# A change to a kernel

A Trainium2 kernel in Tile. Each change is traced through the code before it is run; then its result is given, and at the end why.

## The inputs

From the reference program:

~~~python
D_MODEL = 1024
BATCH = 1
SEQ = 256
DEPTH = 2
N_MIXERS = 2
N_MOBA = (DEPTH + 1) // 2
N_GDN = DEPTH // 2
MOBA_HEAD_DIM = 128
MOBA_HEADS = D_MODEL // MOBA_HEAD_DIM
MOBA_WIDTH = MOBA_HEADS * MOBA_HEAD_DIM
MOBA_BLOCK = 256
MOBA_TOP_K = 3
MOBA_Q_CHUNK = 64
MOBA_IN = 4 * MOBA_WIDTH
GDN_HEAD_DIM = 128
GDN_HEADS = D_MODEL // GDN_HEAD_DIM
GDN_WIDTH = GDN_HEADS * GDN_HEAD_DIM
GDN_CONV = 4
GDN_CHUNK = 64
GDN_IN = 4 * GDN_WIDTH + 2 * GDN_HEADS
DEEPNORM_ALPHA = (2.0 * DEPTH) ** 0.25
DEEPNORM_BETA = (8.0 * DEPTH) ** -0.25
LN_EPS = 1e-5
RMS_EPS = 1e-6
L2_EPS = 1e-6
ADA_INIT_SCALE = 0.1
NEG = -1e30
DEPTH_2 = 1
F32 = jnp.float32
EPS = 1e-6
MEM_LEN = 256
GRID_W = 64
CONV_W = 3
ML_HEADS = 4
ML_HEAD_DIM = 128
ML_WIDTH = ML_HEADS * ML_HEAD_DIM
ML_CHUNK = 64
NA_HEADS = 8
NA_HEAD_DIM = 64
NA_WIDTH = NA_HEADS * NA_HEAD_DIM
NA_WIN_ROWS_MAX = 8
NA_WIN_COLS = 16
XA_HEADS = 4
XA_HEAD_DIM = 128
XA_WIDTH = XA_HEADS * XA_HEAD_DIM
N_BRANCHES = 3
D_FF = 2816
def setup_inputs(seed=0):
    out = dict(first_inputs(seed))
    for name, value in second_inputs(seed + 1).items():
        if name != "x":
            out[name + "_2"] = value
    return out
def setup_inputs(seed=0):
    import zlib
    import numpy as np
    out = dict(_drawn_inputs(seed))
    spreads = {}
    factors = {'ln_g': 3.083,
     'gdn_norm_w': 25.836,
     'b_ml_igate_2': 64.0,
     'b_ml_conv_2': 21.582,
     'ml_norm_g_2': 19.131,
     'na_rpb_2': 28.637,
     'mem_norm_g_2': 8.0,
     'b_merge_gate_2': 8.0,
     'b_ffn_conv_2': 20.674,
     'ln_b': 4.091,
     'ffn_norm_g_2': 5.72}
    for name, (base, spread) in spreads.items():
        noise = np.random.default_rng([zlib.crc32(name.encode()), seed]).standard_normal(out[name].shape)
        drawn = base * np.exp(spread * noise) if base else spread * noise
        out[name] = __import__('jax').numpy.asarray(drawn.astype(out[name].dtype))
    for name, factor in factors.items():
        out[name] = (out[name] * factor).astype(out[name].dtype)
    return out
~~~

## The kernel

This version passes the check below. Parts that the changes do not touch are left out, as marked.

~~~python
import math
from contextlib import ExitStack
import concourse.bass as bass
import concourse.tile as tile
from concourse import mybir
F32 = mybir.dt.float32
F32R = mybir.dt.float32r
I32 = mybir.dt.int32
AF = mybir.ActivationFunctionType
OP = mybir.AluOpType
AX = mybir.AxisListType
PSUM = bass.MemoryType.PSUM
P = 128
D = 1024
KD = D // P
S = 256
NT = S // P
NEG = -1e30
ALPHA = 4.0 ** 0.25
RMS_EPS = 1e-6
LN_EPS = 1e-5
COLS = {}
# ... lines 23 to 30 left out
NCOLS = _n
ROWS = {}
# ... lines 33 to 40 left out
NROWS = _n
class Parts:
    def __init__(self, his, los, per):
        self.his, self.los, self.per = his, los, per
    def hi(self, k, n=1):
        o = k % self.per
        assert o + n <= self.per
        v = self.his[k // self.per][:, o : o + n]
        return v[:, 0] if n == 1 else v
    def lo(self, k, n=1):
        o = k % self.per
        v = self.los[k // self.per][:, o : o + n]
        return v[:, 0] if n == 1 else v
class Pairs(Parts):
    def __init__(self, K):
        self.K, self.his, self.los, self.per = K, {}, {}, 2
        self.there = set()
    def put(self, k, src):
        i = k // 2
        if i not in self.his:
            self.his[i], self.los[i] = self.K.pair()
        self.K.split(self.hi(k), self.lo(k), src)
        self.there.add(k)
    def need(self, i):
        return Need(lambda: {2 * i, 2 * i + 1} <= self.there)
class Ctx:
    def __init__(self, ctx, tc, a, specs):
        self.tc, self.nc, self.a = tc, tc.nc, a
        pool = lambda name, bufs, **kw: ctx.enter_context(tc.tile_pool(name=name, bufs=bufs, **kw))
        self.pool = pool("sb", 1)
        self.ps = pool("ps", 1, space=PSUM)
        self.n = 0
        self.specs, self.loaded = specs, {}
        self.n_load = self.cur = 0
        self.ring, self.sums, self.ready = [], [], set()
        self.until, self.fence = len(specs), ()
    def behind(self, *fence):
        stack = ExitStack()
        for i in fence or self.fence:
            stack.enter_context(self.tc.issue_after(i.ins))
        return stack
    def t(self, shape, tag, bufs, dt=F32):
        self.n += 1
        return self.pool.tile(shape, dt, tag=tag, bufs=bufs, name=f"{tag}_{self.n}")
    def k4(self, shape=(P, D), dt=F32):
        return self.t(list(shape), "k4", N_K4, dt)
    def raw(self, shape):
        return self.t(shape, "raw", N_RAW)
    def row(self, shape=(P, D), dt=F32):
        return self.t(list(shape), "row", N_ROW, dt)
    def k2(self, shape=(P, 512), dt=F32):
        return self.t(list(shape), "k2", N_K2, dt)
    def p2(self, shape=(P, 512), dt=F32):
        return self.t(list(shape), "p2", N_P2, dt)
    def k1(self, shape=(P, 256), dt=F32):
        return self.t(list(shape), "k1", N_K1, dt)
    def sm(self, shape, dt=F32):
        return self.t(list(shape), "sm", N_SM, dt)
    def mm(self, shape=(P, 512)):
        self.n += 1
        return self.ps.tile(list(shape), F32, tag="mm", bufs=4, name=f"mm_{self.n}")
    def at(self, shape=(P, 512)):
        self.n += 1
        return self.ps.tile(list(shape), F32, tag="at", bufs=4, name=f"at_{self.n}")
    def parts(self, n):
        mk = lambda: [self.k4([P, 4, S], F32R) for _ in range(n // 4)]
        return Parts(mk(), mk(), 4)
    def pair(self):
        b = self.k4([P, 2, 2, S], F32R)
        return b[:, 0], b[:, 1]
    def col(self, name, i=0, n=1):
        o, c = COLS[name]
        assert i + n <= c
        return self.cols[:, o + i : o + i + n]
    def bcast_row(self, name, out, queue=None):
        o, _ = ROWS[name]
        src = self.a["rows"]
        (queue or self.nc.scalar).dma_start(out, bass.AP(src.tensor, o, [[0, P], [1, out.shape[-1]]]))
    def load(self, i):
        nc = self.nc
        while self.n_load <= min(i, len(self.specs) - 1, self.until + 1):
            n = self.n_load
            shape, src, kind, _ = self.specs[n]
            if kind == "raw":
                ws = [self.t([P] + shape, ("hi", "lo")[n % 2], N_HI)]
                nc.sync.dma_start(ws[0], src)
            else:
                ring, tile = (self.ring, self.raw) if kind == "split" else (self.sums, self.k4)
                if ring:
                    self.convert_one(ring.pop())
                ring.append(n)
                k = shape[0] // 2
                ws = [tile([P, k] + shape[1:]) for _ in range(2)]
                for j, w in enumerate(ws):
                    nc.sync.dma_start(w, src[:, j * k : j * k + k])
            self.loaded[n] = ws
            self.n_load += 1
    def convert(self, i):
        for n in sorted(n for n in self.loaded if n <= min(i, self.until) and n not in self.ready):
            self.convert_one(n)
    def convert_one(self, n):
        if n in self.ready:
            return
        self.ready.add(n)
        shape, _, kind, _ = self.specs[n]
        ws = self.loaded[n]
        k = shape[0] // 2
        if kind == "split":
            out = [self.t([P] + shape, tag, N_HI, F32R) for tag in ("hi", "lo")]
            for j, w in enumerate(ws):
                sl = slice(j * k, j * k + k)
                with self.behind():
                    self.split(out[0][:, sl], out[1][:, sl], w)
        elif kind in ("sum0", "sum4"):
            k0 = int(kind[3])
            if k0 == 0:
                self.acc = self.k2([P, shape[1]])
            out = self.acc
            for j, w in enumerate(ws):
                self.weigh(out, w, k0 + j * k)
        else:
            out = self.weigh_pe([w[:, j] for w in ws for j in range(w.shape[1])])
        self.loaded[n] = out
    def unit(self, label, ahead=True):
        i = self.cur
        assert self.specs[i][3] == label, (self.specs[i][3], label)
        if ahead:
            self.load(i + AHEAD - 1)
            self.convert(i + AHEAD - 1)
            self.load(i + AHEAD)
        else:
            self.load(i)
            self.convert(i)
        self.cur += 1
        return self.loaded.pop(i)
    def fm(self, out, w, m, x, kcs, first, last):
        hi, lo = w
        for j, (kw, kx) in enumerate(kcs):
            st, en = first and j == 0, last and j == len(kcs) - 1
            wh, wl = hi[:, kw, m * P : (m + 1) * P], lo[:, kw, m * P : (m + 1) * P]
            self.nc.tensor.matmul(out, wh, x.hi(kx), start=st, stop=False)
            self.nc.tensor.matmul(out, wh, x.lo(kx), start=False, stop=False)
            self.nc.tensor.matmul(out, wl, x.hi(kx), start=False, stop=en)
    def fm2(self, out, w, x):
        for k in range(KD):
            for m in range(2):
                self.fm(out[:, m], w, m, x, [(k, k)], k == 0 and m == 0, k == KD - 1 and m == 1)
    def tm(self, out, w, c0, x, t, kcs, first, last):
        hi, lo = w
        n = out.shape[-1]
        for j, (kw, kx) in enumerate(kcs):
            st, en = first and j == 0, last and j == len(kcs) - 1
            ah, al = x.hi(kx)[:, t * P : (t + 1) * P], x.lo(kx)[:, t * P : (t + 1) * P]
            self.nc.tensor.matmul(out, ah, hi[:, kw, c0 : c0 + n], start=st, stop=False)
            self.nc.tensor.matmul(out, ah, lo[:, kw, c0 : c0 + n], start=False, stop=False)
            ins = self.nc.tensor.matmul(out, al, hi[:, kw, c0 : c0 + n], start=False, stop=en)
        return ins
# ... lines 198 to 203 left out
        def residue(c):
            nc.vector.tensor_scalar(w, v, c, None, op0=OP.mult)
            if n == 1:
                nc.vector.scalar_tensor_tensor(u, y, w, y, op0=OP.mult, op1=OP.mult)
            else:
                nc.vector.tensor_mul(u, y, y)
                nc.vector.tensor_mul(u, u, w)
# ... lines 211 to 217 left out
    def weigh(self, acc, w, k0):
        for k in range(w.shape[1]):
            c = self.cs[:, k0 + k : k0 + k + 1]
            if k0 + k == 0:
                self.nc.vector.tensor_scalar(acc, w[:, k], c, None, op0=OP.mult)
            else:
                self.nc.vector.scalar_tensor_tensor(acc, w[:, k], c, acc, op0=OP.mult, op1=OP.add)
    def weigh_pe(self, ws):
        ps = self.at([P, 256])
        for k, w in enumerate(ws):
            g = k % 4
            self.nc.tensor.matmul(ps[32 * g : 32 * g + 32], self.cs[:, k : k + 1].broadcast_to([P, 32]), w,
                                  start=k < 4, stop=k >= 4)
        acc = self.k1([P, 256])
        self.nc.scalar.activation(acc, ps, AF.Copy, scale=1.0 / 32)
        return acc
    def split(self, hi, lo, src):
        self.nc.scalar.activation(hi, src, AF.Copy)
        self.nc.vector.tensor_tensor(lo, src, hi, op=OP.subtract)
N_K4, N_ROW, N_K2, N_P2, N_K1, N_SM, N_HI, N_RAW = 12, 2, 13, 9, 22, 26, 3, 4
AHEAD = 3
URGENT = 1000
HASTE = (0, 0, 100, 200)
def block(w, c0, n=256, k0=0, kc=KD, kind="split", label=""):
    return ([kc, n], w[k0 * P : (k0 + kc) * P, c0 : c0 + n].rearrange("(k p) n -> p k n", p=P), kind, label)
ALL8 = [(k, k) for k in range(KD)]
def constants(K):
    nc = K.nc
    K.ones = K.t([P, P], "ones", 1)
    nc.vector.memset(K.ones, 1.0)
    K.ident = K.t([P, P], "ident", 1)
    nc.gpsimd.affine_select(K.ident, K.ones, pattern=[[1, P]], compare_op=OP.is_equal, fill=0.0,
                            base=0, channel_multiplier=-1)
    K.two = K.t([32, 16], "two", 1)
    nc.vector.tensor_add(K.two, K.ident[:32, 0:16], K.ident[:32, 16:32])
    K.causal = K.t([P, 3, P], "causal", 1)
# ... lines 254 to 257 left out
def token_T(K, x, t, dst):
    for k in range(KD):
        K.nc.tensor.transpose(dst[k // 4][:, k % 4, :], x[:, t, k * P : (k + 1) * P], K.ident)
def scaled_T(K, ps, h, cols, sc, sh, t0, n):
    nc = K.nc
    for j, k in enumerate(cols):
        s1 = sc[:, k : k + 1]
        hi, lo = h.hi(k)[:, t0 : t0 + n], h.lo(k)[:, t0 : t0 + n]
        if sh is None:
            nc.scalar.activation(hi, ps[:, j], AF.Copy, scale=s1)
            ins = nc.vector.scalar_tensor_tensor(lo, ps[:, j], s1, hi, op0=OP.mult, op1=OP.subtract)
        else:
            f = K.k1([P, n])
            act = nc.scalar.activation(f, ps[:, j], AF.Identity, scale=s1, bias=sh[:, k : k + 1])
            nc.vector.tensor_copy(hi, f)
            ins = nc.vector.tensor_tensor(lo, f, hi, op=OP.subtract)
    return (ins,) if sh is None else (act, ins)
def urgent(K):
    return K.tc.high_priority(offset=URGENT)
class Need:
    def __init__(self, ready=None):
        self.ready = ready
def product(mm, *args):
    *args, n = args
    for j in range(n):
        mm(*args, ALL8[j * KD // n : (j + 1) * KD // n], j == 0, j == n - 1)
        if j < n - 1:
            yield
def drive(K, lane, width, ahead=0, phases=1):
    queue, active, when, n = [], [], {}, 0
    def step(every=True):
        nonlocal n
        while queue and len(active) < width:
            active.append(queue.pop(0))
            free = [sum(when[g] == p for g in active[:-1]) for p in range(phases)]
            when[active[-1]] = free.index(min(free))
        n += 1
        with (K.tc.high_priority(offset=ahead) if ahead else ExitStack()):
            for g in list(active):
                if every or when[g] == n % phases:
                    if next(g, Need) is Need:
                        active.remove(g)
    for got in lane:
        if isinstance(got, Need):
            while (queue or active) if got.ready is None else not got.ready():
                assert queue or active
                step()
            continue
        if got:
            queue.extend(got)
        step(False)
    while queue or active:
        step()
def hasten(K, chain, ahead):
    while True:
        with K.tc.high_priority(offset=ahead):
            if next(chain, Need) is Need:
                return
        yield
def tile_split(K, labels):
    units = {}
    for u, t in ((0, 0), (1, 0), (2, 0), (0, 1), (3, 0), (1, 1), (2, 1), (3, 1)):
        if t == 0:
            units[u] = K.unit(labels[u])
        yield u, units[u], t
def out_proj(K, label, o, evac, hold, before=None):
    ps = [[K.mm() for _ in range(2)] for _ in range(NT)]
    def part(t, n, g, w):
        ins = K.tm(ps[t][n], w, 512 * n, o, t, [(0, 2 * g), (1, 2 * g + 1)], g == 0, g == 3)
        if g == 3:
            with urgent(K):
                evac(t, n, ps[t][n])
        return ins
    held = []
    for g in range(4):
        if before and g in before:
# ... lines 334 to 346 left out
    def rest(*after):
        with ExitStack() as stack:
            for i in (ins,) + after:
                stack.enter_context(K.tc.issue_after(i.ins))
            for n in range(2):
                for g, w in held:
                    part(1, n, g, w)
    return rest
def slab_specs(w, label):
    return [block(w, 0, n=D, k0=2 * g, kc=2, label=label) for g in range(4)]
def silu_c(K):
    nc = K.nc
    K.cs = K.t([P, 8], "cs", 1)
    e = K.sm([P, 8])
    nc.scalar.activation(e, K.col("c", 0, 8), AF.Tanh, scale=0.5)
    nc.vector.tensor_scalar(e, e, 0.5, 0.5, op0=OP.mult, op1=OP.add)
    nc.vector.tensor_mul(K.cs, e, K.col("c", 0, 8))
def mod_cols(K, accs):
    ps = K.at([P, len(accs), 2])
    for j, acc in enumerate(accs):
        for m in range(2):
            K.nc.tensor.matmul(ps[:, j, m : m + 1], acc[:, m * P : (m + 1) * P], K.ones[:, 0:1], start=True, stop=True)
    return ps
def mod_gate(K, gate, c, acc):
    n = acc.shape[-1]
    ps = K.at([P, n])
    K.nc.tensor.matmul(ps, K.ones, acc, start=True, stop=True)
    sl = gate[:, c : c + n]
    K.nc.vector.tensor_add(sl, sl, ps)
def ada_specs(a, layer, c, kind="raw"):
    return [block(a["ada_w"][layer], c * D + u * 256, kind=kind, label=f"ada{layer}{c}") for u in range(4)]
def ada_sums(a, layer, c, n):
    return [block(a["ada_w"][layer], c * D + 512 * n, 512, k0, 4, f"sum{k0}", f"ada{layer}{c}") for k0 in (0, 4)]
def residual_ln(K, x, t, n, y, gate, stats):
    nc = K.nc
    sl = slice(512 * n, 512 * n + 512)
    tmp = K.k2()
    nc.vector.tensor_mul(tmp, y, gate[:, sl])
    nc.vector.scalar_tensor_tensor(x[:, t, sl], x[:, t, sl], ALPHA, tmp, op0=OP.mult, op1=OP.add)
    nc.vector.bn_stats(stats[:, n], x[:, t, sl])
def ln_scale(K, stats):
    mv, v = K.sm([P, 2]), K.sm([P, 1])
    K.nc.vector.bn_aggr(mv, stats)
    K.nc.vector.tensor_scalar(v, mv[:, 1:2], LN_EPS, None, op0=OP.add)
    return mv[:, 0:1], K.rsqrt(v, 1)
def moba_specs(a):
    w = a["moba_w_in"][0]
    first = [([2, 4, 256], w[2 * P * g : 2 * P * g + 2 * P].rearrange("(k p) (j n) -> p k j n", p=P, j=4)[:, :, :, 0:256],
              "split", "moba") for g in range(4)]
    return first, [block(w, j * D + 256 * i, label=f"moba{j}") for i in range(1, 4) for j in range(4)]
def moba_first(K, w, h, g, ps):
    hi, lo = w
    for j in range(4):
        w = hi[:, :, j], lo[:, :, j]
        kcs = [(0, 2 * g), (1, 2 * g + 1)]
        for m in range(2):
            first, last = g == 0 and m == 0, g == 3 and m == 1
            if j == 2:
                K.tm(ps[j][:, m], w, 0, h, m, kcs, first, last)
            else:
                K.fm(ps[j][:, m], w, m, h, kcs, first, last)
def moba_out(K, ps, j):
    if j == 3:
        return silu_from(K, ps)
    sb = K.p2([P, 2, 256])
    K.nc.scalar.activation(sb, ps, AF.Copy)
    return sb
# ... lines 414 to 433 left out
def silu_from(K, ps):
    nc = K.nc
    shape = list(ps.shape)
    th, z = K.p2(shape), K.p2(shape)
    nc.scalar.activation(th, ps, AF.Tanh, scale=0.5)
    nc.scalar.activation(z, ps, AF.Copy, scale=0.5)
    nc.vector.scalar_tensor_tensor(z, th, 1.0, z, op0=OP.add, op1=OP.mult)
    return z
def moba_head(K, q, k, v, z, ob, i, h):
    nc = K.nc
    scale = P ** -0.5
    ps = K.at([P, 3, P])
# ... lines 446 to 448 left out
    nc.vector.scalar_tensor_tensor(s, ps, scale, K.causal, op0=OP.mult, op1=OP.add)
    mx, sm, rs = K.sm([P, 2]), K.sm([P, 2]), K.sm([P, 2])
    for t, sl in ((0, s[:, 0]), (1, s[:, 1:3].rearrange("p a b -> p (a b)"))):
        nc.vector.tensor_reduce(mx[:, t : t + 1], sl, axis=AX.X, op=OP.max, negate=True)
        nc.scalar.activation(sl, sl, AF.Exp, bias=mx[:, t : t + 1], accum_out=sm[:, t : t + 1])
    yield
    nc.vector.reciprocal(rs, sm)
    for t, sl in ((0, s[:, 0]), (1, s[:, 1:3])):
        nc.scalar.activation(sl, sl, AF.Copy, scale=rs[:, t : t + 1])
# ... lines 458 to 473 left out
    ps = [K.at([P, 4, P]) for _ in range(2)]
# ... lines 475 to 479 left out
        f, sl = K.k2([P, 4, P]), slice(t * P, t * P + P)
# ... lines 481 to 483 left out
        hi, lo = h.hi(4 * b, 4)[:, :, sl], h.lo(4 * b, 4)[:, :, sl]
        last = nc.scalar.activation(hi, f, AF.Copy), nc.vector.tensor_tensor(lo, f, hi, op=OP.subtract)
    return last
LEVELS = (1, 2, 4, 8, 16)
DIAG = [slice(32 * g, 32 * g + 32) for g in range(4)]
def gdn_constants(K):
    nc = K.nc
    K.tri = K.t([P, P], "tri", 1)
    nc.gpsimd.affine_select(K.tri, K.ones, pattern=[[1, P]], compare_op=OP.is_ge, fill=0.0,
                            base=0, channel_multiplier=-1)
    K.eye32 = K.t([P, 32], "eye32", 1)
    for g in DIAG:
        nc.vector.tensor_copy(K.eye32[g], K.ident[g, g])
def level_masks(K):
    nc = K.nc
    K.lev = K.t([P, len(LEVELS), 32], "causal", 1)
# ... lines 500 to 507 left out
        nc.gpsimd.affine_select(o, o, pattern=[[2 * s, nb], [0, s]], compare_op=OP.is_gt, fill=0.0,
                                base=s, channel_multiplier=-1)
    for g in DIAG[1:]:
        nc.gpsimd.dma_start(K.lev[g], K.lev[0:32])
def gdn_specs(a):
    w = a["gdn_w_in"][0]
    s = []
    for i in range(4):
        for j in range(3):
            s.append(block(w, j * D + 256 * i, label=f"gdn{j}"))
    return s
def softplus_parts(K, x, n):
    nc = K.nc
    e = K.sm([P, n])
    nc.scalar.activation(e, x, AF.Abs)
    nc.scalar.activation(e, e, AF.Exp, scale=-1.0)
    nc.scalar.activation(e, e, AF.Ln, bias=1.0)
    return e
def gate_weights(K, w_src):
    nc = K.nc
    raw = K.t([P, KD, 16], "gw", 2)
    nc.scalar.dma_start(raw, w_src.rearrange("(k p) n -> p k n", p=P))
    w = K.t([P, KD, 32], "gwp", 2, F32R)
    K.split(w[:, :, 0:16], w[:, :, 16:32], raw)
    return w
def gate_rows(K, w, h):
    nc = K.nc
    ps = K.at([32, S])
# ... lines 536 to 548 left out
def gdn_gates(K, w, h, res):
# ... lines 550 to 573 left out
    G = K.t([P, 16], "G", 1)
# ... lines 575 to 587 left out
        ps = K.at([P, 4, P])
# ... lines 589 to 595 left out
        nc.gpsimd.affine_select(dec, dec, pattern=[[0, 4], [1, P]], compare_op=OP.is_ge, fill=NEG,
                                base=0, channel_multiplier=-1)
# ... lines 598 to 612 left out
    th = K.p2([P, 2, S])
    nc.scalar.activation(th, c, AF.Tanh)
    nc.vector.scalar_tensor_tensor(c, th, 1.0, c, op0=OP.add, op1=OP.mult)
    return c
def bc3(x):
    return x[:, :, None].broadcast_to([P, x.shape[1], P])
def gdn_lane(K, h, o, gates, chains, zs, norm, gate, accs):
# ... lines 620 to 638 left out
    for i in range(4):
        ps = yield from proj(K, "gz", h, True, 1)
        mod_gate(K, gate, 256 * i, accs[i])
        zs[i] = gdn_z(K, ps, norm)
        yield
def transposes(K, src, n=4):
    ps = K.at([P, n, P])
    for m in range(n):
        K.nc.tensor.transpose(ps[:, m], src[:, m], K.ident)
    return ps
def gdn_pair(K, qkv, gates, zs, ob, i):
# ... lines 650 to 652 left out
    be, ege, ede = [x[:, 2 * i : 2 * i + 2].rearrange("p h t -> p (h t)") for x in (beta, eg, ed)]
# ... lines 654 to 686 left out
    ps = transposes(K, v)
# ... lines 688 to 691 left out
    ps = transposes(K, kb)
# ... lines 693 to 695 left out
    ps = K.at([P, 4, P])
    for m in range(4):
        nc.tensor.matmul(ps[:, m], k[:, m], kbT[:, m], start=True, stop=True)
    LT = K.k2([P, 4, P])
    nc.vector.tensor_mul(LT, ps, decr)
    small = [P, 4, 32]
    M = K.k1(small)
    for n, g in enumerate(DIAG):
        (act(M[g], LT[g, :, g]) if n % 2 else nc.vector.tensor_copy(M[g], LT[g, :, g]))
    R, T = K.k1(small), K.k1(small)
    def level(n):
        Mo = K.k1(small)
        nc.gpsimd.tensor_mul(Mo, M, K.lev[:, n][:, None, :].broadcast_to(small))
        return Mo
    def blocks(out, a, b):
        for m in range(4):
            for g in DIAG:
                nc.tensor.matmul(out[g, m], a[g, m], b[g, m], start=True, stop=True)
# ... lines 714 to 717 left out
    RF, TF = K.k2([P, 4, P]), K.k1([64, 4, 64])
    nc.gpsimd.memset(RF, 0.0)
    nc.gpsimd.memset(TF[0:32, :, 32:], 0.0)
    ps = K.at([P, 4, P])
# ... lines 722 to 726 left out
    for n, s in enumerate(LEVELS):
# ... lines 728 to 731 left out
        A = K.k1(small)
# ... lines 733 to 745 left out
    A = K.k1(small)
# ... lines 747 to 765 left out
    A = K.k1([P, 4, 64])
# ... lines 767 to 804 left out
    X = K.k2([P, 4, P])
# ... lines 806 to 820 left out
    ps = transposes(K, X)
# ... lines 822 to 824 left out
def gdn_z(K, ps, norm):
    nc = K.nc
    th, z = K.p2([P, 2, S]), K.p2([P, 2, S])
    nc.scalar.activation(th, ps, AF.Tanh, scale=0.5)
    nc.scalar.activation(z, ps, AF.Copy, scale=0.5)
    nc.vector.scalar_tensor_tensor(z, th, 1.0, z, op0=OP.add, op1=OP.mult)
    v = z.rearrange("p t (h n) -> p t h n", n=P)
    nc.gpsimd.tensor_mul(v, v, norm[:, None, None, :].broadcast_to([P, NT, 2, P]))
    return v
def second_constants(K):
    nc = K.nc
    K.trl = K.t([P, P], "trl", 1)
    nc.gpsimd.affine_select(K.trl, K.ones, pattern=[[-1, P]], compare_op=OP.is_ge, fill=0.0,
                            base=0, channel_multiplier=1)
def rms_scale(K, parts):
    nc = K.nc
    ss = K.sm([P, 1])
    if parts.shape[1] > 1:
        nc.vector.tensor_reduce(ss, parts, axis=AX.X, op=OP.add)
        parts = ss
    nc.vector.tensor_scalar(ss, parts, 1.0 / D, RMS_EPS, op0=OP.mult, op1=OP.add)
    return K.rsqrt(ss, 1)
def rms_diag(K, parts):
    dg = K.k1([P, P])
    K.nc.vector.tensor_scalar(dg, K.ident, rms_scale(K, parts), None, op0=OP.mult)
    return dg
def tile_T(K, x, t0, h, g):
    for b in range(2):
        ps = K.at([P, 4, P])
        for k in range(4):
            c = (4 * b + k) * P
            K.nc.tensor.transpose(ps[:, k], x[:, c : c + P], K.ident)
        scaled_T(K, ps, h, range(4 * b, 4 * b + 4), g, None, t0, P)
def mem_specs(a):
    w = a["w_mem_kv"]
    return [block(w[0], 256 * u, label="mem") for u in range(4)]
class MemKV:
    def __init__(self, K):
        self.K, self.w, self.fence = K, {}, K.fence
    def keys(self, h):
        return self.kv[h // 2][:, h % 2]
    def values(self, t, h):
        return self.kv[2 + h // 2][:, t, h % 2 * P : h % 2 * P + P]
    def prep(self):
        K, nc = self.K, self.K.nc
        self.h = K.parts(8)
        for _ in range(4):
            yield
        for t in range(NT):
            m = K.row()
            nc.scalar.dma_start(m, K.a["mem"][0][t * P : (t + 1) * P, :])
            yield
            ss = K.sm([P, 2])
            for n in range(2):
                junk = K.k2()
                with K.behind(*self.fence):
                    nc.scalar.activation(junk, m[:, 512 * n : 512 * n + 512], AF.Square, accum_out=ss[:, n : n + 1])
            nc.gpsimd.tensor_mul(m, m, rms_scale(K, ss).broadcast_to([P, D]))
            yield
            yield
            tile_T(K, m, t * P, self.h, K.col("mem_g", 0, 8))
    def take(self, u):
        if u not in self.w:
            self.w[u] = self.K.unit("mem")
        return ()
    def lane(self, u0, u1):
        K = self.K
        for u in range(u0, u1):
            if u % 2 == 0:
                t = K.k4([P, 2, 2, 256])
                self.kv = (self.kv if u else []) + [t[:, 0], t[:, 1]]
            self.take(u)
            w = self.w.pop(u)
            ps = K.at([P, 2, 256])
            for j in range(2):
                if u < 2:
                    K.fm(ps[:, j], w, j, self.h, ALL8, True, True)
                else:
                    K.tm(ps[:, j], w, 0, self.h, j, ALL8, True, True)
                if j == 0:
                    yield
            K.nc.scalar.activation(self.kv[u], ps, AF.Copy)
            yield
def proj(K, label, h, token_major=False, n=1):
    w = K.unit(label)
    ps = K.mm([P, 2, S])
    for m in range(2):
        if token_major:
            yield from product(K.tm, ps[:, m], w, 0, h, m, n)
        else:
            yield from product(K.fm, ps[:, m], w, m, h, n)
        if m == 0:
            yield
    return ps
def proj_sb(K, label, h, token_major=False):
    ps = yield from proj(K, label, h, token_major, 2)
    sb = K.p2([P, 2, S])
    K.nc.scalar.activation(sb, ps, AF.Copy)
    return sb
def softmax_T(K, s, scale):
    nc = K.nc
    mx, sm, rs = K.sm([P, 2]), K.sm([P, 2]), K.sm([P, 2])
    nc.vector.tensor_reduce(mx, s, axis=AX.X, op=OP.max, negate=True)
    if scale != 1.0:
        nc.vector.tensor_scalar(mx, mx, scale, None, op0=OP.mult)
    p = K.k2([P, NT, 256])
    for t in range(NT):
        nc.scalar.activation(p[:, t], s[:, t], AF.Exp, bias=mx[:, t : t + 1], scale=scale,
                             accum_out=sm[:, t : t + 1])
    yield
    nc.vector.reciprocal(rs, sm)
    for t in range(NT):
        nc.scalar.activation(p[:, t], p[:, t], AF.Copy, scale=rs[:, t : t + 1])
    yield
    pt = K.at([P, NT, 256])
    for kt in range(2):
        for t in range(NT):
            nc.tensor.transpose(pt[:, kt, t * P : (t + 1) * P], p[:, t, kt * P : (kt + 1) * P], K.ident)
    out = K.k2([P, 2, 256])
    nc.scalar.activation(out, pt, AF.Copy)
    yield
    return out
def xa_head(K, q, mem, h, y):
    nc = K.nc
    ps = K.at([P, NT, 256])
    for t in range(NT):
        nc.tensor.matmul(ps[:, t], q[:, t * P : (t + 1) * P], mem.keys(h), start=True, stop=True)
    p = yield from softmax_T(K, ps, P ** -0.5)
    o = K.at([P, S])
    for kt in range(2):
        nc.tensor.matmul(o, mem.values(kt, h), p[:, kt], start=kt == 0, stop=kt == 1)
    K.split(y.hi(h), y.lo(h), o)
def na_bias(K, h):
    nc = K.nc
    b = K.k2([P, 6, 64])
    src = K.a["rpb"]
    for r2 in range(2):
        nc.scalar.dma_start(b[64 * r2 : 64 * r2 + 64],
                            bass.AP(src.tensor, (h * 15 + 5 - r2) * 128, [[1, 64], [128, 6], [1, 64]]))
    for r2 in range(2):
        v = b[64 * r2 : 64 * r2 + 64]
        lo = v[:, :, 16:64]
        nc.gpsimd.affine_select(lo, lo, pattern=[[0, 6], [-1, 48]], compare_op=OP.is_ge, fill=NEG,
                                base=47 + 8, channel_multiplier=-1)
        hi = v[:, :, 0:48]
        nc.gpsimd.affine_select(hi, hi, pattern=[[0, 6], [1, 48]], compare_op=OP.is_gt, fill=NEG,
                                base=8 - 63, channel_multiplier=1)
    return b
def both(gens):
    out = [None] * len(gens)
    left = set(range(len(gens)))
    while left:
        for j in sorted(left):
            try:
                next(gens[j])
            except StopIteration as e:
                out[j] = e.value
                left.discard(j)
        if left:
            yield
    return out
def na_pair(K, q, k, v, hp, vcol, y):
    nc = K.nc
    bias = [na_bias(K, 2 * hp + j) for j in range(2)]
    ss = []
    for hh in range(2):
        sl = slice(64 * hh, 64 * hh + 64)
        ps = K.at([P, NT, 256])
        for t in range(NT):
            qh, ql = [z[sl, t * P : (t + 1) * P] for z in q]
            nc.tensor.matmul(ps[:, t], qh, k[0][sl], start=True, stop=False)
            nc.tensor.matmul(ps[:, t], qh, k[1][sl], start=False, stop=False)
            nc.tensor.matmul(ps[:, t], ql, k[0][sl], start=False, stop=True)
        s = K.k2([P, NT, 256])
        for t in range(NT):
            nc.vector.scalar_tensor_tensor(s[:, t].rearrange("p (k j) -> p k j", j=64),
                                           ps[:, t].rearrange("p (k j) -> p k j", j=64), 0.125,
                                           bias[hh][:, 2 - 2 * t : 6 - 2 * t, ::-1], op0=OP.mult, op1=OP.add)
        ss.append(softmax_T(K, s, 1.0))
    yield
    p = yield from both(ss)
    o = K.at([P, S])
    for kt in range(2):
        for hh in range(2):
            nc.tensor.matmul(o[64 * hh : 64 * hh + 64], v[:, kt, vcol + 64 * hh : vcol + 64 * hh + 64], p[hh][:, kt],
                             start=kt == 0, stop=kt == 1)
    K.split(y.hi(hp), y.lo(hp), o)
def ml_gates(K, w, h, res):
    nc = K.nc
    bc = K.t([P, 16], "mlb", 1)
    K.bcast_row("b_ig", bc[:, 0:8])
    K.bcast_row("b_fg", bc[:, 8:16])
    gt = yield from gate_rows(K, w, h)
    gv = gt.rearrange("p t (d w h) -> p t d w h", d=2, w=2)
    ig, f = K.sm([P, NT, 8]), K.sm([P, NT, 8])
    for t in range(NT):
# ... lines 1021 to 1028 left out
    ps = K.at([P, NT, 8])
    mm = nc.tensor.matmul
    mm(ps[:, 0, 0:4], K.tri, lf[:, 0, 0:4], start=True, stop=True)
    mm(ps[:, 1, 0:4], K.tri, lf[:, 1, 0:4], start=True, stop=False)
    mm(ps[:, 1, 0:4], K.ones, lf[:, 0, 0:4], start=False, stop=True)
    mm(ps[:, 1, 4:8], K.trl, lf[:, 1, 4:8], start=True, stop=True)
    mm(ps[:, 0, 4:8], K.trl, lf[:, 0, 4:8], start=True, stop=False)
    mm(ps[:, 0, 4:8], K.ones, lf[:, 1, 4:8], start=False, stop=True)
    F, b = K.t([P, NT, 8], "mlF", 1), K.t([P, NT, 8], "mlbb", 1)
    nc.vector.tensor_copy(F, ps)
# ... lines 1039 to 1058 left out
    nc.scalar.activation(nf, nf, AF.Exp, scale=-1.0)
# ... lines 1060 to 1076 left out
    th = K.k2([P, 2, S])
    nc.scalar.activation(th, c, AF.Tanh)
    nc.vector.scalar_tensor_tensor(c, th, 1.0, c, op0=OP.add, op1=OP.mult)
    return c
def ml_head(K, q, k, va, og, gates, h, y):
# ... lines 1082 to 1095 left out
    for d in range(2):
# ... lines 1097 to 1099 left out
        W = K.k2([P, 3, P])
# ... lines 1101 to 1103 left out
        nc.scalar.activation(W, W, AF.Exp, scale=-1.0)
        dg = W[:, 0:3:2]
        nc.gpsimd.affine_select(dg, dg, pattern=[[0, 2], [1 - 2 * d, P]], compare_op=OP.is_ge, fill=0.0,
                                base=0, channel_multiplier=2 * d - 1)
# ... lines 1108 to 1111 left out
        yield
    for d, W in enumerate(Ws):
        r = 4 * d + h
        ps = K.at([P, NT, 129])
        prods = ((0, ((0, 0),)), (1, ((1, 0), (2, 1)))) if d == 0 else ((0, ((0, 0), (1, 1))), (1, ((2, 1),)))
        for jt, lst in prods:
            for n, (bl, st) in enumerate(lst):
                nc.tensor.matmul(ps[:, jt], W[:, bl], va[:, st], start=n == 0, stop=n == len(lst) - 1)
        n1, n2 = K.sm([P, NT]), K.sm([P, NT])
        nc.vector.tensor_scalar(n1, ps[:, :, 128], -1.0, None, op0=OP.mult)
# ... lines 1122 to 1124 left out
        for jt in range(NT):
            if d == 0:
                nc.scalar.activation(hs[:, jt], ps[:, jt, :P], AF.Copy, scale=n1[:, jt : jt + 1])
            else:
                nc.vector.scalar_tensor_tensor(hs[:, jt], ps[:, jt, :P], n1[:, jt : jt + 1], hs[:, jt],
                                               op0=OP.mult, op1=OP.add)
        yield
    junk, ss = K.k1([P, P]), K.sm([P, NT])
    for t in range(NT):
        nc.scalar.activation(junk, hs[:, t], AF.Square, accum_out=ss[:, t : t + 1])
    u = K.sm([P, NT])
    nc.vector.tensor_scalar(u, ss, 1.0 / P, RMS_EPS, op0=OP.mult, op1=OP.add)
    r = K.rsqrt(u, NT)
    yield
    pt = K.at([P, S])
    for t in range(NT):
        nc.vector.scalar_tensor_tensor(hs[:, t], hs[:, t], r[:, t : t + 1], og[:, t], op0=OP.mult, op1=OP.mult)
    yield
    for t in range(NT):
        nc.tensor.transpose(pt[:, t * P : (t + 1) * P], hs[:, t], K.ident)
    K.split(y.hi(h), y.lo(h), pt)
C_MLQ, C_MLK, C_MLV, C_MLO, C_G, C_NA, C_XA, C_MG = 0, 512, 1024, 1536, 2048, 2064, 3600, 4112
def in2_specs(a):
    w = a["w_in2"][0]
    b = lambda c, label: block(w, c, label=label)
    s = [b(C_MLV, "mlv"), b(C_MLV + 256, "mlv"), b(C_MLO, "mlo"), b(C_MLO + 256, "mlo")]
    s += [b(C_XA, "xa")]
    for u in range(2):
        s += [b(C_MLQ + 256 * u, "mlq"), b(C_MLK + 256 * u, "mlk")]
    for u in range(2):
        s += [b(C_NA + 512 * j + 256 * u, "na") for j in range(3)]
    s += [b(C_XA + 256, "xa")]
    for hf in range(2):
        s += [b(C_MG + D * br + 512 * hf + 256 * u, "mg") for br in range(3) for u in range(2)]
    for hf in range(2):
        s += [block(a[n][0], 512 * hf, n=512, kc=4, label="br") for n in ("br_ml", "br_na", "br_xa")]
    return s + slab_specs(a["w_out2"][0], "wo")
def merge_gates(K, h, hf, g):
    nc = K.nc
    for br in range(3):
        for u in range(2):
            ps = yield from proj(K, "mg", h, False, 2)
            t = (K.p2, K.k2)[hf]([P, 2, S])
            for m in range(2):
                ch = 8 * br + 4 * hf + 2 * u + m
                nc.scalar.activation(t[:, m], ps[:, m], AF.Tanh, scale=0.5, bias=K.mgb[:, ch : ch + 1])
            g.append(t)
            yield
def merge(K, ys, g, mg, hf):
    nc = K.nc
    acc = [K.k2([P, 2, S]) for _ in range(2)]
    for br in range(3):
        w = K.unit("br")
        for u in range(2):
            ps = K.mm([P, 2, S])
            for m in range(2):
                K.fm(ps[:, m], w, 2 * u + m, ys[br], ALL8[:4], True, True)
            gt = g[2 * br + u]
            if br == 0:
# ... lines 1184 to 1190 left out
        hi, lo = mg.hi(c, 2), mg.lo(c, 2)
        nc.scalar.activation(hi, acc[u], AF.Copy, scale=0.5)
        nc.vector.scalar_tensor_tensor(lo, acc[u], 0.5, hi, op0=OP.mult, op1=OP.subtract)
def ffn_specs(a):
    s = []
    up, dn = a["w_up"][0], a["w_down"][0]
    for i in range(11):
        s += [block(up, 256 * i, label="fa"), block(up, 2816 + 256 * i, label="fu")]
        s += [block(dn, 0, n=1024, k0=2 * i, kc=2, label="fd")]
    return s
def ffn_act(K, h, rb, i, before):
# ... lines 1202 to 1205 left out
        ps = K.at([P, 2, S])
# ... lines 1207 to 1226 left out
    nc.scalar.activation(g, g, AF.Tanh, scale=0.044715 * math.sqrt(2.0 / math.pi))
# ... lines 1228 to 1231 left out
    return Parts([ah], [al], 2)
def ffn_down(K, block, y, t, halves=(0, 1)):
    i, act, w = block
    for n in halves:
        K.tm(y[t][n], w, 512 * n, act, t, [(0, 0), (1, 1)], i == 0, i == 10)
def second_prep(K):
    nc = K.nc
    K.mlw, K.mlcb, K.mgb = K.t([P, 24], "mlw", 1), K.t([P, 8], "mlcb", 1), K.t([P, 24], "mgb", 1)
    nc.vector.tensor_scalar(K.mlw, K.col("ml_conv", 0, 24), 0.5, None, op0=OP.mult)
    nc.vector.tensor_scalar(K.mlcb, K.col("ml_conv_b", 0, 8), 0.5, None, op0=OP.mult)
    nc.vector.tensor_scalar(K.mgb, K.col("merge_b", 0, 24), 0.5, None, op0=OP.mult)
def second_lane(K, h, mem, va, og, ys, g):
    nc = K.nc
    gates = []
    ys += [K.parts(4) for _ in range(3)]
    def xa(u):
        q = yield from proj_sb(K, "xa", h)
        yield [xa_head(K, q[:, m], mem, 2 * u + m, ys[2]) for m in range(2)]
    yield [ml_gates(K, K.gw[1], h, gates)]
    yield from xa(0)
    for u in range(2):
        ps = yield from proj(K, "mlq", h, False, 2)
        q = ml_conv_silu(K, ps, 2 * u)
        yield
        ps = yield from proj(K, "mlk", h, False, 2)
        k = ml_conv_silu(K, ps, 4 + 2 * u)
        yield [ml_head(K, q[:, m], k[:, m], va[:, :, 2 * u + m], og[u][:, :, P * m : P * m + P], gates, 2 * u + m,
                       ys[0]) for m in range(2)]
    for u in range(2):
        qk = []
        for _ in range(2):
            ps = yield from proj(K, "na", h, False, 2)
            qk.append([K.p2([P, 2, S], F32R) for _ in range(2)])
            K.split(*qk[-1], ps)
            yield
        v = yield from proj_sb(K, "na", h, True)
        q, k = qk
        yield [na_pair(K, [z[:, m] for z in q], [z[:, m] for z in k], v, 2 * u + m, P * m, ys[1]) for m in range(2)]
    yield from xa(1)
    for hf in range(2):
        yield from merge_gates(K, h, hf, g)
    yield Need()
def second(K, x, mem, h, late):
    nc, a = K.nc, K.a
    va = K.row([P, NT, 4, 129])
    og = K.p2([P, NT, 256]), K.p2([P, NT, 256])
    mlg = K.k2([P, 512])
    K.bcast_row("ml_g", mlg)
    nc.vector.memset(va[:, :, :, 128:129], 1.0)
    for u, w, t in tile_split(K, ("mlv", "mlv", "mlo", "mlo")):
        if t == 1 and late:
            late()
            late = None
        ps = K.mm([P, 256])
        K.tm(ps, w, 0, h, t, ALL8, True, True)
        if u < 2:
            nc.scalar.activation(va[:, t, 2 * u : 2 * u + 2, 0:P], ps.rearrange("p (h n) -> p h n", n=P), AF.Copy)
        else:
            th = K.k1()
            nc.scalar.activation(th, ps, AF.Tanh, scale=0.5)
            nc.vector.tensor_scalar(th, th, 0.5, 0.5, op0=OP.mult, op1=OP.add)
            nc.gpsimd.tensor_mul(og[u - 2][:, t], th, mlg[:, 256 * (u - 2) : 256 * (u - 1)])
    ys, g = [], []
    drive(K, second_lane(K, h, mem, va, og, ys, g), 3, phases=2)
    mg = K.parts(8)
    h = K.parts(8)
    def evac(t, n, ps):
        xs = x[:, t, 512 * n : 512 * n + 512]
        nc.vector.tensor_add(xs, xs, ps)
        pt = K.at([P, 4, P])
        for k in range(4):
            nc.tensor.transpose(pt[:, k], xs[:, k * P : k * P + P], K.ident)
        scaled_T(K, pt, h, range(4 * n, 4 * n + 4), K.col("ffn_g", 0, 8), None, t * P, P)
    def merged():
        for hf in range(2):
            yield from merge(K, ys, g[6 * hf : 6 * hf + 6], mg, hf)
    for _ in merged():
        pass
    run(out_proj(K, "wo", mg, evac, (2, 3)))()
    rb = K.k1()
    def scale():
        ps = K.at([P, S])
        for t in range(NT):
            ss = K.sm([P, 2])
            for n in range(2):
                junk = K.k2()
                nc.scalar.activation(junk, x[:, t, 512 * n : 512 * n + 512], AF.Square, accum_out=ss[:, n : n + 1])
            dg = rms_diag(K, ss)
            nc.tensor.matmul(ps[:, t * P : t * P + P], K.ones, dg, start=True, stop=True)
        nc.scalar.activation(rb, ps, AF.Copy)
    y = [[K.mm() for _ in range(2)] for _ in range(NT)]
    fg = K.row()
    K.bcast_row("final_g", fg)
    pend = []
    for i in range(11):
        act = ffn_act(K, h, rb, i, scale if i == 0 else None)
        pend.append((i, act, K.unit("fd")))
        if 1 <= i < 9:
            block = pend.pop(0)
            for t in range(NT):
                ffn_down(K, block, y, t)
# ... lines 1333 to 1351 left out
def run(gen):
    while True:
        try:
            next(gen)
        except StopIteration as e:
            return e.value
# ... lines 1358 to 1364 left out
    late = [z for n in range(2) for l, c in ((0, 2), (1, 1), (1, 0)) for z in ada_sums(a, l, c, n)]
# ... lines 1366 to 1373 left out
def fused(ctx, tc, a):
    nc = tc.nc
    K = Ctx(ctx, tc, a, all_specs(a))
    x = K.t([P, NT, D], "x", 1)
    K.cols = K.t([P, NCOLS], "cols", 1)
# ... lines 1379 to 1389 left out
    def modulation(u):
        accs = []
        for c in (1, 0):
            accs.append(K.unit(f"ada0{c}", False))
        return mod_cols(K, accs)
    def transposed(u):
        xt = K.at([P, 2, S])
        for j in range(2):
            for t in range(NT):
                nc.tensor.transpose(xt[:, j, t * P : (t + 1) * P], x[:, t, (2 * u + j) * P : (2 * u + j + 1) * P],
                                    K.ident)
        return xt
    def modulated(u, ps):
        xt = transposed(u)
        sl = slice(2 * u, 2 * u + 2)
        for j, b in enumerate((bias0, K.col("ada_b0", 0, 8))):
            nc.vector.tensor_add(mods[j][:, sl], ps[:, j], b[:, sl])
        scaled_T(K, xt, h, (2 * u, 2 * u + 1), mods[0], mods[1], 0, S)
# ... lines 1408 to 1416 left out
    K.conv = K.t([P, 96], "conv", 1)
# ... lines 1418 to 1421 left out
    K.gw, gw = [], (a["gdn_w_in"][0][:, 4 * D : 4 * D + 16], a["w_in2"][0][:, C_G : C_G + 16])
# ... lines 1423 to 1444 left out
    def evac(t, n, ps):
        with K.behind(*order.get((t, n), ())):
            residual_ln(K, x, t, n, ps, gate, stats[t])
    def lane():
        nonlocal h
        yield from moba_lane(K, h, o, first, more())
        nc.vector.tensor_mul(mods[4], mods[2], K.col("ln_g0", 0, 8))
        nc.vector.tensor_mul(mods[5], mods[2], K.col("ln_b0", 0, 8))
        nc.vector.tensor_add(mods[5], mods[5], mods[3])
        K.until = K.cur + 3
        rest = yield from out_proj(K, "mo", o, evac, (1, 2, 3))
        raw = []
        for u in range(4):
            src, n = ada_specs(a, 1, 2)[u][1], (4, 4, 2, 2)[u]
            raw.append([(K.k4 if n == 4 else K.p2)([P, n, 256]) for _ in range(KD // n)])
            for j, w in enumerate(raw[u]):
                nc.sync.dma_start(w, src[:, n * j : n * j + n])
        def norm_x(t):
            m, r = ln_scale(K, stats[t])
            return nc.vector.tensor_scalar(x[:, t], x[:, t], m, r, op0=OP.subtract, op1=OP.mult)
        with urgent(K):
            ins = norm_x(0)
        rest(ins)
        h = K.parts(8)
        with urgent(K):
            done = next_h(K, x, 0, h, mods[4], mods[5])
            ins = norm_x(1)
        K.until, K.fence = len(K.specs), (done[0], ins)
        K.load(K.cur + 1)
        K.convert(K.cur)
        accs[:] = [K.weigh_pe([w[:, j] for w in raw[u] for j in range(w.shape[1])]) for u in range(4)]
        with urgent(K):
            K.fence = next_h(K, x, 1, h, mods[4], mods[5])
    drive(K, lane(), 3, 100)
    gate, fence = gate1, K.fence
    def affine_x():
# ... lines 1481 to 1483 left out
        for _ in range(4):
            yield
        for n in range(2):
            sl = slice(512 * n, 512 * n + 512)
            for t in range(NT):
                with K.behind(*fence):
                    nc.vector.tensor_mul(x[:, t, sl], x[:, t, sl], gb[0][:, sl])
                    nc.vector.tensor_add(x[:, t, sl], x[:, t, sl], gb[1][:, sl])
                yield
    level_masks(K)
    o = Pairs(K)
    mem = MemKV(K)
    late = []
    def lane():
        nonlocal h
        gates = []
        chains = [gdn_gates(K, K.gw[0], h, gates), affine_x(), mem.prep()]
        yield from gdn_lane(K, h, o, gates, chains, {}, norm, gate1, accs)
        def take2():
            yield from mem.take(2)
            K.until = K.cur + 1
        rest = yield from out_proj(K, "go", o, evac, (3,), {1: mem.lane(0, 1), 2: mem.lane(1, 2), 3: take2()})
        gb = [K.k4() for _ in range(2)]
        K.bcast_row("ln_g1", gb[0])
        K.bcast_row("ln_b1", gb[1])
        def norm_x(t):
            m, r = ln_scale(K, stats[t])
            nc.vector.scalar_tensor_tensor(x[:, t], x[:, t], m, gb[0], op0=OP.subtract, op1=OP.mult)
            ln = nc.vector.scalar_tensor_tensor(x[:, t], x[:, t], r, gb[1], op0=OP.mult, op1=OP.add)
            ss = K.sm([P, 2])
            for n in range(2):
                junk = K.k2()
                nc.scalar.activation(junk, x[:, t, 512 * n : 512 * n + 512], AF.Square, accum_out=ss[:, n : n + 1])
            r, y = rms_scale(K, ss), K.k4()
            nc.scalar.activation(y[:, 0:512], x[:, t, 0:512], AF.Copy, scale=r)
            return y, ln, nc.vector.tensor_scalar(y[:, 512:], x[:, t, 512:], r, None, op0=OP.mult)
        with urgent(K):
            dg, ln, scaled = norm_x(0)
        order[1, 0], order[1, 1] = (ln,), (scaled,)
        rest()
        K.until, K.fence = len(K.specs), (scaled,)
        for _ in mem.lane(2, 4):
            pass
        h = K.parts(8)
        with urgent(K):
            tile_T(K, dg, 0, h, K.col("mix_g", 0, 8))
            dg1, ln, _ = norm_x(1)
        K.fence = (ln,)
        def last():
            with urgent(K):
                tile_T(K, dg1, P, h, K.col("mix_g", 0, 8))
            K.fence = ()
        late.append(last)
    drive(K, lane(), 4)
    second(K, x, mem, h, late[0])
_WEIGHTS = {
    "x": "x", "ada_w": "ada_w", "moba_w_in": "moba_w_in", "moba_w_out": "moba_w_out",
    "gdn_w_in": "gdn_w_in", "gdn_w_out": "gdn_w_out", "mem": "mem_2", "w_in2": "w_in_2",
    "w_mem_kv": "w_mem_kv_2", "br_ml": "w_br_ml_2", "br_na": "w_br_na_2", "br_xa": "w_br_xa_2",
    "w_out2": "w_out_2", "w_up": "w_ffn_up_2", "w_down": "w_ffn_down_2",
}
def _pack(i):
    import numpy as np
    f = lambda n: np.asarray(i[n])
    vec = {
        "ada_b0": f("ada_b")[0], "ada_b1": f("ada_b")[1], "ln_g0": f("ln_g")[0], "ln_g1": f("ln_g")[1],
        "ln_b0": f("ln_b")[0], "ln_b1": f("ln_b")[1], "gdn_conv": f("gdn_conv_w"), "ml_conv": f("w_ml_conv_2"),
        "ml_conv_b": f("b_ml_conv_2"), "merge_b": f("b_merge_gate_2"), "mix_g": f("mix_norm_g_2"),
        "mem_g": f("mem_norm_g_2"), "ffn_g": f("ffn_norm_g_2"), "ffn_conv": f("w_ffn_conv_2"),
        "ffn_conv_b": f("b_ffn_conv_2"), "c": f("c"), "gate_b0": f("ada_b")[0, 2 * D :],
# ... lines 1554 to 1561 left out
def kernel(**inputs):
# ... lines 1563 to 1569 left out
    for n, v in arrays.items():
        v = np.ascontiguousarray(v)
        feed[f"in_{n}"] = v
        aps[n] = nc.dram_tensor(f"in_{n}", v.shape, mybir.dt.from_np(v.dtype), kind="ExternalInput").ap()
    aps["out"] = nc.dram_tensor("out_0", (1, S, D), F32, kind="ExternalOutput").ap()
# ... lines 1575 to 1579 left out
~~~

## The check

Each version is built for the chip and then run in the instruction-level simulator with its race detector on. The run must end, and the outputs must be finite and agree with the reference within bounds. A version can fail by a data race, a semaphore race, a deadlock, NaN or inf, wrong values, a read of memory that it has not written, or a refusal by the build. The simulator fills memory that was never written with NaN and refuses most reads of bytes that still belong to an earlier tile. Tile gives a tile its slot at its first write; tiles of one tag take their slots in the order in which the code first writes them, while other ready work may be reordered; a deadlock over slots is found when the kernel is built. The race detector takes semaphore waits and drains, with what follows from them, as order. Queue order serves between TensorE's matmuls and transposes, except in the row-tile case below; on another engine it does not order a compute instruction's write after an earlier compute instruction's read, whatever the distance. It also counts as data races, when nothing orders them, two engines on one PSUM bank and 32-partition quadrant, reads included; two matmuls from different row tiles of one tiling mode into one bank and quadrant; and two Pool instructions in which different Q7 cores both read or both write the same 16 partitions, the cores being counted from each operand's start partition. A wait on an engine's compute instruction covers its earlier compute instructions. Most reads of SBUF or PSUM bytes last written under another tensor's name are refused, padding included.

## Change 1, to the kernel above

~~~diff
--- before.py
+++ after.py
@@ -954,20 +954,20 @@
     for kt in range(2):
         nc.tensor.matmul(o, mem.values(kt, h), p[:, kt], start=kt == 0, stop=kt == 1)
     K.split(y.hi(h), y.lo(h), o)
-def na_bias(K, h):
-    nc = K.nc
-    b = K.k2([P, 6, 64])
+def na_bias(K, hp):
+    nc = K.nc
+    b = K.k4([P, 2, 6, 64])
     src = K.a["rpb"]
     for r2 in range(2):
         nc.scalar.dma_start(b[64 * r2 : 64 * r2 + 64],
-                            bass.AP(src.tensor, (h * 15 + 5 - r2) * 128, [[1, 64], [128, 6], [1, 64]]))
+                            bass.AP(src.tensor, (2 * hp * 15 + 5 - r2) * 128, [[1, 64], [15 * 128, 2], [128, 6], [1, 64]]))
     for r2 in range(2):
-        v = b[64 * r2 : 64 * r2 + 64]
+        v = b[64 * r2 : 64 * r2 + 64].rearrange("p h k j -> p (h k) j")
         lo = v[:, :, 16:64]
-        nc.gpsimd.affine_select(lo, lo, pattern=[[0, 6], [-1, 48]], compare_op=OP.is_ge, fill=NEG,
+        nc.gpsimd.affine_select(lo, lo, pattern=[[0, 12], [-1, 48]], compare_op=OP.is_ge, fill=NEG,
                                 base=47 + 8, channel_multiplier=-1)
         hi = v[:, :, 0:48]
-        nc.gpsimd.affine_select(hi, hi, pattern=[[0, 6], [1, 48]], compare_op=OP.is_gt, fill=NEG,
+        nc.gpsimd.affine_select(hi, hi, pattern=[[0, 12], [1, 48]], compare_op=OP.is_gt, fill=NEG,
                                 base=8 - 63, channel_multiplier=1)
     return b
 def both(gens):
@@ -985,7 +985,7 @@
     return out
 def na_pair(K, q, k, v, hp, vcol, y):
     nc = K.nc
-    bias = [na_bias(K, 2 * hp + j) for j in range(2)]
+    bias = na_bias(K, hp)
     ss = []
     for hh in range(2):
         sl = slice(64 * hh, 64 * hh + 64)
@@ -999,7 +999,7 @@
         for t in range(NT):
             nc.vector.scalar_tensor_tensor(s[:, t].rearrange("p (k j) -> p k j", j=64),
                                            ps[:, t].rearrange("p (k j) -> p k j", j=64), 0.125,
-                                           bias[hh][:, 2 - 2 * t : 6 - 2 * t, ::-1], op0=OP.mult, op1=OP.add)
+                                           bias[:, hh, 2 - 2 * t : 6 - 2 * t, ::-1], op0=OP.mult, op1=OP.add)
         ss.append(softmax_T(K, s, 1.0))
     yield
     p = yield from both(ss)
~~~

### Trace

1. The diff, hunk by hunk.
 - `na_bias(K, hp)`: one tile `K.k4([P, 2, 6, 64])` replaces a `K.k2([P, 6, 64])` per head. The bias moves from tag "k2" (13 slots) to tag "k4" (12 slots).
 - DMA source: offset `(2 * hp * 15 + 5 - r2) * 128`, pattern `[[1, 64], [15 * 128, 2], [128, 6], [1, 64]]`. There are two DMAs per pair on the scalar queue, where there were four.
 - The `rearrange("p h k j -> p (h k) j")` view and the affine patterns `[0, 12]`: one pair of selects per 64-partition half covers both heads.
 - `na_pair`: `bias = na_bias(K, hp)`, read as `bias[:, hh, 2 - 2 * t : 6 - 2 * t, ::-1]`.
 No PSUM tile or explicit semaphore changes.

2. Source addresses. The old start for head h was `(h*15+5-r2)*128`. For h = 2hp+1 this is the new start plus 15*128 = 1920, the step of the new dim. For hp=0, r2=1 the start is 4*128 = 512. For hp=3, r2=0 the start is 95*128 = 12160, and the last element is 12160+63+1920+640+63 = 14846. Head 7 reached the same element before: (105+5)*128+63+640+63 = 14846. The same bytes are read, so the values are unchanged.

3. Destination. `b[64*r2 : 64*r2+64]` is [64,2,6,64], 768 fp32 per partition, contiguous, so the shapes match. The source has four non-unit dims. The Trainium skill does not give a dim limit for a plain DMA, so this stays an uncertainty about the build rather than a finding.

4. Masks. With strides 384, 64, 1, h and k merge exactly into 12 rows of 64. The slices `[:, :, 16:64]` and `[:, :, 0:48]` keep their column coefficients, base and channel multiplier. The row coefficient is 0, so 12 rows receive the same mask as 6 did. Each select covers its own 64 partitions. The tile is in SBUF, which Pool may access.

5. Bias read. For t=0, rows 2:6 of head hh; for t=1, rows 0:4. `bias[:, hh, ...]` gives [P,4,64] with j reversed, as before. Both heads' rows are written by the two DMAs before the read, under this tile's name.

6. Tile size: 768*4 = 3072 B against 4096 B for a k4 slot, so the tag does not grow. The question left is whether one of the 12 k4 slots is free when the bias is first written.

7. Live k4 tiles during `second_lane`:
 - `h = K.parts(8)`: `n // 4` = 2 his and 2 los, so 4 slots. They are read until the last `proj(K, "mg", h, ...)` of `merge_gates` with hf=1.
 - `mem`: `t = K.k4([P, 2, 2, 256])` at u=0 and u=2, so 2 slots. `keys(h)` is `kv[h // 2]` and `values` is `kv[2 + h // 2]`; heads 2 and 3 read kv[1], in the first tile, and kv[3], in the second. Both tiles live until the heads from `xa(1)`.
 - `ys += [K.parts(4) for _ in range(3)]`: one hi and one lo each, 6 slots once written, kept for `merge`.
 Sum 4+2+6 = 12 = `N_K4`. The original kernel fills the tag exactly, and a bias tile would be a thirteenth.

8. Slots are taken only at first write, so the early pairs may fit. Suppose that before na_pair 0, h, mem, ys[2] and ys[0] are written: 10 slots. Bias 0 takes the 11th and is released after its two head reads. Bias 1 can take the 12th or a freed one. Then `K.split(y.hi(hp), y.lo(hp), o)` writes ys[1] and takes both. The first trips can pass.

9. Last trip, na_pair 3. `drive` has width 3 and a FIFO queue: `ml_gates`, two `xa_head`, four `ml_head`, na_pair 0 to 3, then the `xa_head` 2 and 3. Ten generators precede na_pair 3, and at most two are still active when it starts. So at least one of the first two xa_heads, two ml_heads and one na_pair have ended. Each writes its `ys` hi and lo before it ends (the tail of `ml_head` prints `K.split(y.hi(h), y.lo(h), pt)`). Hence all 6 ys slots are held.

10. Could h or the mem tiles be released first? The xa_heads 2 and 3 stand behind na_pair 3 in the queue, so both mem tiles still have readers later in the code. For h, the lane might run ahead of the queue: `step(False)` advances each generator about every second lane yield. `merge_gates` has 12 projections of four yields each (three inside `proj` with n=2, one after it), 48 in all, following four of `xa(1)`. na_pair takes about five resumptions, so about ten lane yields. With three in flight, na_pair 3 starts well before the 52 yields have gone by, though some counts in `ml_gates` and `ml_head` rest on unseen lines. h is therefore still needed too.

11. Can reordering rescue it? Bias 3's DMA needs a k4 slot. The score tile `s = K.k2(...)` of na_pair 3 is first written by the `scalar_tensor_tensor` that reads the bias. The later `xa_head` goes through `softmax_T`, whose `p = K.k2([P, NT, 256])` comes after that s in tag order. So p cannot take its slot, the head cannot reach `mem.values`, and the mem tiles are not released. The release of h needs the hf=1 gates, which evacuate into k2 tiles: `(K.p2, K.k2)[hf]`. These also come after s. The ys tiles wait for `merge`, later still. The cycle closes: bias slot → release of mem or h → k2 order → s → bias.

12. Other k4 users include `mg` and the new `h` of `second`, which follow `drive`, and the layer-one `o`, `gb` and normalised tiles, which are finished earlier. None adds a slot; none of the 12 is spare.

13. Weighing: addresses, masks and shapes hold. The four-dim DMA is an unsupported doubt. The exhaustion of k4 at the later neighbourhood pairs follows from the printed counts, and Tile finds it while building. The forecast is a deadlock over the k4 slots.

Verdict before the run: it deadlocks (chance of passing: 6 in 100).

### Result

The version deadlocked.

~~~text
DeadlockException: Deadlock detected!
Tile k4_1174_7011 (needed by I-7012, InstDMACopy from kernel.py::962) is waiting for a slot of tag 'k4' of pool 'sb' (bufs=12); all of that tag's slots are held by k4_790_4723, k4_881_5236, k4_892_5357, k4_893_5358, k4_894_5359, k4_895_5360, k4_947_5722, k4_948_5723, k4_949_5724, k4_950_5725, k4_951_5726, k4_952_5727.
Tile at_1212_7212 (needed by I-7213, InstMatmult from kernel.py::951) is waiting for a slot of tag 'at' of pool 'ps' (bufs=4); all of that tag's slots are held by at_1175_7026, at_1177_7036, at_1186_7091, at_1188_7101.
Tile mm_1297_7913 (needed by I-7914, InstMatmult from kernel.py::181) is waiting for a slot of tag 'mm' of pool 'ps' (bufs=4); all of that tag's slots are held by mm_1273_7665, mm_1279_7727, mm_1285_7789, mm_1291_7851.
Tile hi_1299_7965 (needed by I-7967, InstActivation from kernel.py::235) is waiting for a slot of tag 'hi' of pool 'sb' (bufs=3); all of that tag's slots are held by hi_1281_7779, hi_1287_7841, hi_1293_7903.
Tile raw_1317_8043 (needed by I-8045, InstDMACopy from kernel.py::135) is waiting for a slot of tag 'raw' of pool 'sb' (bufs=4); all of that tag's slots are held by raw_1295_7909, raw_1296_7910, raw_1301_7971, raw_1302_7972.
If the tiles on a line above must be live at the same time, raise bufs= for their tag or give some of them another tag.
  line 1575, in kernel: with tile.TileContext(nc) as tc, ExitStack() as ctx:
~~~

## Trying a fix

Steps 7 to 11 found this fault: `k4_1174_7011`, written by the bias DMA at line 962, waits while twelve named tiles hold all of `bufs=12`. The repair needs a slot outside k4; "row" has two, of which `va` keeps one, and already fits 4128 bytes.

~~~diff
--- before.py
+++ after.py
@@ -957,5 +957,5 @@
 def na_bias(K, hp):
     nc = K.nc
-    b = K.k4([P, 2, 6, 64])
+    b = K.row([P, 2, 6, 64])
     src = K.a["rpb"]
     for r2 in range(2):
~~~

The k4 load returns to twelve. Each pair's bias is fully read before `na_pair` first yields, so the next pair's bias waits only on earlier code, and `fg` comes after all four. The 3072 bytes fit under `va`'s 4128, so no space is added. The risks are a long-lived row tile in left-out lines of the `ml_` functions, and the four-dim DMA source in the later build; both seem less likely than a pass. Chance of passing: 83 in 100.

The patched version was refused by the build.

~~~text
ValueError: Unable to balance aps with more than 3 dims for APs row_1110_6646 and in_rpb with shapes [64, 12, 1, 64] and [64, 2, 6, 64]; aps [[768, 64], [64, 12], [1, 1], [1, 64]] and [[1, 64], [1920, 2], [128, 6], [1, 64]]
  Generated at kernel.py:962
  line 1575, in kernel: with tile.TileContext(nc) as tc, ExitStack() as ctx:
~~~

### A second try, on top of the first

The first fault is gone: the message names `row_1110_6646`, and no slot wait is left. A second fault, which the deadlock hid and step 3 left open, now shows at line 962. The destination is contiguous over heads and rows, 2 * 6 = 12, so it is balanced as [64, 12, 1, 64]. The source `[[1, 64], [15 * 128, 2], [128, 6], [1, 64]]` cannot merge its heads, since six rows span 768 elements and the next head starts 1920 on. It keeps four dims, and the build balances at most three. The change's source pattern set this off. A repair can give each DMA one head: `b[64 * r2 : 64 * r2 + 64, j]` against three source dims, starting at `((2 * hp + j) * 15 + 5 - r2) * 128`. The shared tile and the merged masks can stay; only the source line is at fault.

~~~diff
--- before.py
+++ after.py
@@ -960,6 +960,7 @@
     src = K.a["rpb"]
     for r2 in range(2):
-        nc.scalar.dma_start(b[64 * r2 : 64 * r2 + 64],
-                            bass.AP(src.tensor, (2 * hp * 15 + 5 - r2) * 128, [[1, 64], [15 * 128, 2], [128, 6], [1, 64]]))
+        for j in range(2):
+            nc.scalar.dma_start(b[64 * r2 : 64 * r2 + 64, j],
+                                bass.AP(src.tensor, ((2 * hp + j) * 15 + 5 - r2) * 128, [[1, 64], [128, 6], [1, 64]]))
     for r2 in range(2):
         v = b[64 * r2 : 64 * r2 + 64].rearrange("p h k j -> p (h k) j")
~~~

Each DMA now has the source pattern and the contiguous 384-element destination row of the passing kernel, so balancing should hold. The four DMAs cover both heads and both partition halves, so nothing is left unwritten before the selects and the bias read. They write disjoint bytes of one tile. The remaining risk is the merged 12-row select, which the simulator has not yet run; its strides merge exactly, so a pass is much more likely. Chance of passing: 93 in 100.

The patched version passed the check.

The pass confirms the "row" slot, one head per DMA, and the merged masks by their values; nothing ran on a chip. It cures both faults and keeps the shared tile. It gives up the halved DMA count: four per pair again. While `va` holds one of two "row" slots, it also gives up writing a pair's bias before the previous pair's is read. Whether left-out lines use "row" was never seen.

## Why change 1 failed

The rule is stated with the check: tiles of one tag are first written in code order, each needing one of the tag's `bufs` slots. Before the change the bias was in "k2", so the live "k4" tiles just fitted. The second rule comes from the build's message: it cannot balance the two sides of a DMA when more than three dims are left. Here the destination merges heads and rows, and the source cannot. The per-head source kept to three.

On a chip. The build stops while the instructions are being ordered, so no program exists and nothing reaches a chip.

The trace in hindsight. The forecast was right, and step 7 decided it: its 4 + 2 + 6 holders are the twelve in the message. One inference in step 9 is false: with two of the ten generators still active, those two could be both early `xa_head`s, so the count alone does not show that one of them has ended. Its conclusion stands, since all six `ys` tiles are listed as held.

Step 11 is incomplete: it stops the later head at `p`, in "k2" order, whereas the message shows a wait already at a score matmul, `at_1212`, with all four "at" slots held. That tile is likely the later `xa_head`'s. Steps 9 and 11 take na_pair 3 as the pair that blocks. The held "at" tiles look like the scores of two successive pairs, so the waiting bias is likely that of na_pair 2.

Step 10's "well before the 52 yields" rested on unseen lines; `h` being held bears it out. Step 3's doubt, which step 13 set aside as unsupported, was a real fault: with the slots cured, the build refused the four-dim source. The masks and the merged rows of step 4 held in the patched version.

To carry over. When a change moves a tile to another pool tag, add up the tiles of that tag still live at its first write, against `bufs`. Then check whether any holder's release needs work that itself waits for the new tile. When a change also merges DMAs, count on each side the dims that this side cannot merge: one side that stays above three is enough for the refusal if the two must be balanced.
